# A change to a kernel

A Trainium2 kernel in raw Bass. Each change is traced through the code before it is run; then its result is given, and at the end why.

## The inputs

From the reference program:

~~~python
D_MODEL = 1024
BATCH = 1
SEQ = 1024
DEPTH = 1
DEC_BATCH = 8
DEC_SEQ = 4
PAST_LEN = 4096
PAGE_SIZE = 128
N_META = 16
POOL_WIDTH = D_MODEL // 2
POOL_WINDOWS = (2, 4, 8, 16)
POOL_GROUPS = len(POOL_WINDOWS)
POOL_GROUP_DIM = POOL_WIDTH // POOL_GROUPS
POOL_STATE = max(POOL_WINDOWS) - 1
HEAD_DIM = 64
N_HEADS = (D_MODEL // 2) // HEAD_DIM
N_KV_HEADS = 2
GROUP = N_HEADS // N_KV_HEADS
WINDOW = 128
ATTN_BLOCK = 128
ATTN_SCALE = HEAD_DIM ** -0.5
NUM_BUCKETS = 32
MAX_DISTANCE = 128
Q_DIM = N_HEADS * HEAD_DIM
KV_DIM = N_KV_HEADS * HEAD_DIM
OFF_Q = POOL_WIDTH
OFF_K = OFF_Q + Q_DIM
OFF_V = OFF_K + KV_DIM
OFF_GA = OFF_V + KV_DIM
OFF_GB = OFF_GA + D_MODEL
IN_DIM = OFF_GB + D_MODEL
PEER_HEADS = 8
N_KEYS = 128
N_EXPERTS = N_KEYS * N_KEYS
PEER_TOPK = 16
PEER_QDIM = 256
PEER_HALF = PEER_QDIM // 2
PEER_BLOCK = 128
ALPHA = (2 * DEPTH) ** 0.25
BETA = (8 * DEPTH) ** -0.25
LN_EPS = 1e-5
kernel_name = 'hybrid_pool_swa_peer_step'
_drawn_inputs = setup_inputs
def setup_inputs(seed: int = 0) -> dict:
    key = jax.random.key(seed)
    ks = jax.random.split(key, 24)
    nrm = lambda k, shape, scale: jax.random.normal(k, shape, jnp.float32) * scale
    w_cache = min(WINDOW, PAST_LEN)
    return {
        'x_prompt': nrm(ks[0], (BATCH, SEQ, D_MODEL), 1.0),
        'x_sample': nrm(ks[1], (DEC_BATCH, DEC_SEQ, D_MODEL), 1.0),
        'cache_k': nrm(ks[2], (DEPTH, DEC_BATCH, w_cache, N_KV_HEADS, HEAD_DIM), 1.0),
        'cache_v': nrm(ks[3], (DEPTH, DEC_BATCH, w_cache, N_KV_HEADS, HEAD_DIM), 1.0),
        'state_pool': nrm(ks[4], (DEPTH, DEC_BATCH, POOL_STATE, POOL_WIDTH), 1.0),
        'meta_tokens': nrm(ks[5], (N_META, D_MODEL), 1.0),
        'rel_bias_table': nrm(ks[6], (NUM_BUCKETS, N_HEADS), 0.5),
        'w_in': nrm(ks[7], (DEPTH, D_MODEL, IN_DIM), D_MODEL ** -0.5),
        'w_pool_mix': nrm(ks[8], (DEPTH, POOL_GROUPS, POOL_GROUP_DIM, POOL_GROUP_DIM), POOL_GROUP_DIM ** -0.5),
        'pool_scale': 1.0 + nrm(ks[9], (DEPTH, POOL_WIDTH), 0.1),
        'attn_sinks': nrm(ks[10], (DEPTH, N_HEADS), 1.0),
        'w_up_pool': nrm(ks[11], (DEPTH, POOL_WIDTH, D_MODEL), POOL_WIDTH ** -0.5),
        'w_up_attn': nrm(ks[12], (DEPTH, Q_DIM, D_MODEL), Q_DIM ** -0.5),
        'w_out': nrm(ks[13], (DEPTH, D_MODEL, D_MODEL), BETA * D_MODEL ** -0.5),
        'ln1_g': 1.0 + nrm(ks[14], (DEPTH, D_MODEL), 0.02),
        'ln1_b': nrm(ks[15], (DEPTH, D_MODEL), 0.02),
        'peer_w_query': nrm(ks[16], (DEPTH, D_MODEL, PEER_HEADS * PEER_QDIM), D_MODEL ** -0.5),
        'peer_sub_keys': nrm(ks[17], (DEPTH, PEER_HEADS, 2, N_KEYS, PEER_HALF), PEER_HALF ** -0.5),
        'peer_u': nrm(ks[18], (DEPTH, N_EXPERTS, D_MODEL), D_MODEL ** -0.5),
        'peer_v': nrm(ks[19], (DEPTH, N_EXPERTS, D_MODEL), BETA),
        'ln2_g': 1.0 + nrm(ks[20], (DEPTH, D_MODEL), 0.02),
        'ln2_b': nrm(ks[21], (DEPTH, D_MODEL), 0.02),
    }
def setup_inputs(seed=0):
    import zlib
    import numpy as np
    out = dict(_drawn_inputs(seed))
    spreads = {}
    factors = {'meta_tokens': 2.724, 'attn_sinks': 8.0, 'ln2_g': 2.948, 'ln2_b': 2.748}
    for name, (base, spread) in spreads.items():
        noise = np.random.default_rng([zlib.crc32(name.encode()), seed]).standard_normal(out[name].shape)
        drawn = base * np.exp(spread * noise) if base else spread * noise
        out[name] = __import__('jax').numpy.asarray(drawn.astype(out[name].dtype))
    for name, factor in factors.items():
        out[name] = (out[name] * factor).astype(out[name].dtype)
    return out
~~~

## The kernel

This version passes the check below. Parts that the changes do not touch are left out, as marked.

~~~python
from contextlib import ExitStack
from itertools import accumulate
import concourse.bass as bass
from concourse import mybir
F32 = mybir.dt.float32
I32 = mybir.dt.int32
U32 = mybir.dt.uint32
ALU = mybir.AluOpType
ACT = mybir.ActivationFunctionType
AX = mybir.AxisListType
P = 128
D = 1024
DC = D // P
SIZES = (1, 2, 2, 3)
GROUPS = len(SIZES)
BLK = max(SIZES)
# ... lines 17 to 35 left out
TOPK = 16
# ... lines 37 to 40 left out
WITH = 2
# ... lines 42 to 109 left out
class Clock:
    def __init__(self, g):
# ... lines 112 to 116 left out
        blocks = SIZES[g] + (g == WITH)
# ... lines 118 to 125 left out
        for pos in range(POS_OUT, POS_QRY):
            cost[pos] = blocks * P
        items = [("start", 0, 3.5 if g > 1 else 0)]
        for pos in ORDER[g][1 if g == 1 else 0:POS_QRY]:
            if pos == POS_GATE:
                items.append(("attention", 0, 0))
            if pos == POS_UP:
                items.append(("mix", wide / 2, 1.6 * self.q if g else 0))
# ... lines 134 to 136 left out
        items.append(("norm", 0, ((3.2 if g else 2.7) + 1.2 * blocks) * self.q))
# ... lines 138 to 153 left out
        if g == 0:
            back = self.place["norm"] - NORM0
# ... lines 156 to 162 left out
    def scores(self, k):
        if self.g:
            return self.query(k) + self.behind + 0.1
        return self.query(k) + (1.05 if k == 1 else 1.45 if k < AHEAD else 0.8)
    def norm(self):
        return self.place["norm"] + (1.0 if self.g else 0.3) * self.q
    def norm_of(self, b):
        return self.norm() + 1.0 * self.q * b
    def scaled(self, b):
        last = self.norm_of(SIZES[self.g] + (self.g == WITH) - 1)
# ... lines 173 to 175 left out
    def mixing(self):
        return self.place["mix"] if self.g else self.place[POS_GATE + 12] - 0.1
    def attention(self, i, f):
# ... lines 179 to 181 left out
        period = (self.place["mix"] - at - 0.5) / passes(self.g)
# ... lines 183 to 188 left out
CLOCKS = [Clock(g) for g in range(GROUPS)]
def group_of(b):
    return max(g for g in range(GROUPS) if FIRST[g] <= max(b, 0))
def plan_retrieval():
    plan = {}
    now = -100.0
    for n, b in enumerate(PEERS):
        g = group_of(b)
        plan[n] = []
        for k, (a, z) in enumerate(BY[n]):
            if n == 0:
                ready, step = ((-21.2, 0.6), (-2.4, 0.4), (3.2, 0.5), (10.5, 0.6), (19.2, 0.7))[k]
            elif b < 0:
                ready, step = now, 0.45
            elif b == FIRST[g]:
                ready, step = CLOCKS[g].scores(2 * z - 1) + 1.6, 0.5 * CLOCKS[g].q
# ... lines 205 to 211 left out
def plan_gates():
    out = []
    for n, b in enumerate(PEERS):
        if b < 0:
            spans = BY[n]
        elif n == 0:
            spans = BY[n]
        elif b == FIRST[group_of(b)]:
# ... lines 220 to 229 left out
def plan_sums():
# ... lines 231 to 238 left out
    for g in range(1, GROUPS):
# ... lines 240 to 242 left out
        blocks = SIZES[g] + (g == WITH)
# ... lines 244 to 248 left out
        for k in range(N_OUT):
            put(pe, t.unit(POS_OUT + k), 1.55 * blocks, 1.5)
        for k in range(len(STEPS[g])):
            put(pe, t.query(k), 8 * 0.0015 * wide + 0.26 * blocks)
# ... lines 253 to 260 left out
        for b in range(blocks):
            put(dve, t.norm_of(b), 4.0)
# ... lines 263 to 324 left out
JOIN = {ROWS34: RING,
        BIAS: BATCH * int(CLOCKS[-1].attention(passes(GROUPS - 1) - 1, 0.96) + MARGIN),
        ATT: BATCH * int(CLOCKS[-1].norm_of(BLK - 1) + MARGIN),
        XT: BATCH * int(CLOCKS[-1].scores(15) + MARGIN),
        WEIGHTS: BATCH * int(CLOCKS[-1].scores(15) + MARGIN) + 1}
# ... lines 330 to 347 left out
def interleave(*parts):
    heads = [[next(p), k, p] for k, p in enumerate(parts)]
# ... lines 350 to 359 left out
def layer_kernel(nc, xT, x_rows, xs_rows, w_a, w_q, uv, table, sinks, sink_rows, w_mix, pool_scale,
# ... lines 361 to 363 left out
    with ExitStack() as ctx:
# ... lines 365 to 370 left out
        iota = sb("iota", [P, TOPK])
# ... lines 372 to 389 left out
        moments = sb("moments", [P, BLK, 4])
# ... lines 391 to 395 left out
        idx = sb("idx", [P, LISTS, SLOTS], I32)
# ... lines 397 to 406 left out
        warm = sb("warm", [P, 1])
# ... lines 408 to 443 left out
        S = att[:, 0:1024]
# ... lines 445 to 473 left out
        ln1_var, ln1_std, x1_ready = sem("ln1_var"), sem("ln1_std"), sem("x1_ready")
# ... lines 475 to 506 left out
        def nth(g, b):
            return FIRST[g] + b + 1 + (1 if g > WITH else 0)
        def joined(g):
            return range(SIZES[g] + (g == WITH))
# ... lines 511 to 544 left out
        def _(sp):
# ... lines 546 to 566 left out
            def load_rows(g):
                for b in range(FIRST[g], FIRST[g] + SIZES[g]):
# ... lines 569 to 571 left out
                    elif n == 3:
# ... lines 573 to 619 left out
            def repeat_samples():
                sp.wait_ge(x1_ready, nth(WITH, SIZES[WITH]))
# ... lines 622 to 652 left out
        def _(pool):
            pool.wait_ge(early_out, 16 * EARLY_STORES)
            for n in range(len(PEERS)):
                for j in range(N_SLOTS[n]):
# ... lines 657 to 659 left out
                    for k, (h0, _) in enumerate(BY[n]):
# ... lines 661 to 671 left out
                    elif TILE[s] == BIAS:
                        hold(pool, max_ready, 2 * BLOCKS)
                    elif TILE[s] == ATT:
                        hold(pool, x1_ready, BLOCKS + 1)
                    elif TILE[s] == XT:
                        hold(pool, qry_ready, 16 * GROUPS)
                    elif TILE[s] == WEIGHTS:
# ... lines 679 to 684 left out
        def _(act):
            copy = ACT.Copy
            def constants():
                yield -900.0
                for dst, src in ((onehot[0:32], onehot_c), (lmask[0:HEADS], linemask_c), (tab[0:32], table),
                                 (sel[0:DSEQ], sel_c)):
                    act.dma_start(dst, src).then_inc(bias_in, 16)
                for dst, src in ((flip, flip_c), (ident[:, :], ident_c), (sink[:, :], sinks.partition_broadcast(P)),
                                 (pscale[:, :], pool_scale), (wmix, w_mix), (iota[:, :], iota_c),
                                 (ln2g[:, :], ln2_g.partition_broadcast(P)),
                                 (ln2b[:, :], ln2_b.partition_broadcast(P)), (sel4[:, :], sel4_c)):
                    act.dma_start(dst, src).then_inc(consts, 16)
            def experts():
                for n in range(len(PEERS)):
                    eye, width = (sel4, SAMP) if n == SAMPLES else (ident, P)
                    for m in range(BATCH0[n], BATCH0[n + 1]):
                        k = m % SMALL
                        yield m
                        act.wait_ge(dot_done, BATCH * (m + 1))
                        at = BATCH * m - SLOT0[n]
                        for e, (peer, a, _, _) in enumerate(GATES):
                            if peer == n and a * TOPK == at:
                                act.wait_ge(gate_ready, e + 1)
                        nc.scalar.activation(hgelu[:, k, :], hdot[:, k, :], ACT.Gelu)
                        act.drain()
                        for j in range(BATCH):
                            w = nc.scalar.activation(hw[:, k, j:j + 1], hgelu[:, k, j:j + 1], copy,
                                                     scale=gate[:, n % LISTS, at + j:at + j + 1])
                        w.then_inc(w_ready, 1)
                        act.drain()
                        for j in range(BATCH):
                            s = BATCH * m + j
                            if on_dve(s):
                                continue
                            r = pe_slots(s) - 1
                            if r >= DIAGS:
                                act.wait_ge(slot_free, r - DIAGS + 1)
                            nc.scalar.activation(diag[:, r % DIAGS, 0:width], eye[:, :], copy,
                                                 scale=hw[:, k, j:j + 1]).then_inc(diag_done, 1)
            def results():
                for n, b in enumerate(PEERS):
                    rows = P if b >= 0 else SAMP
                    if n == len(PEERS) - 1:
                        yield BATCH0[n + 1] + 0.2
                        nc.scalar.activation(warm[:, :], iota[:, 1:2], ACT.Sqrt)
                    yield BATCH0[n + 1] + 3.0
                    act.wait_ge(ln2_var, n + 1)
                    nc.scalar.activation(moments2[0:rows, 2:3], moments2[0:rows, 1:2], ACT.Sqrt).then_inc(ln2_std, 1)
                    yield BATCH0[n + 1] + 7
                    act.wait_ge(y_ready, n + 1)
                    dst, src = (y_prompt[b], row_of(b)) if b >= 0 else (y_sample, x1s)
                    if n < len(PEERS) - 1:
                        act.dma_start(dst, src).then_inc(y_out[n % ROWS], 16)
                        continue
                    act.dma_start(dst[:, 0:512], src[:, 0:512]).then_inc(y_out[n % ROWS], 16)
                    act.wait_ge(y_ready, n + 2)
                    act.dma_start(dst[:, 512:1024], src[:, 512:1024]).then_inc(y_out[n % ROWS], 16)
            def softmaxes():
                for k, (n, a, z, at) in enumerate(GATES):
                    yield at + 1.2
                    e = gate[:, n % LISTS, a * TOPK:z * TOPK]
                    act.wait_ge(gmax_ready, k + 1)
                    nc.scalar.activation(e, e, ACT.Exp).then_inc(gexp_done, 1)
            def position_bias():
                yield CLOCKS[0].unit(POS_POOL + 1) + 1.1
                for n in range(2):
                    act.wait_ge(bias_ps, n + 1)
                    nc.scalar.activation(bias[:, 4 * n:4 * n + 4, :].rearrange("p h j -> p (h j)"), wide[n][:, :],
                                         copy).then_inc(bias_sb, 1)
            def projections(g):
                t = CLOCKS[g]
                cz, w = cols(g), SIZES[g] * P
                for pos in range(PROJ):
# ... lines 758 to 775 left out
                    elif pos == POS_V:
# ... lines 777 to 780 left out
                    elif pos < POS_Q:
# ... lines 782 to 787 left out
                    elif pos < POS_GATE:
# ... lines 789 to 805 left out
                act.wait_ge(pt_ready, k + 1)
                if k:
                    act.wait_ge(o_ready, k)
                nc.scalar.activation(PT, wide[1][:, :], copy).then_inc(pt_evac, 1)
                yield t.attention(i, 0.96)
                act.wait_ge(o_ready, k + 1)
                rows = slice(HD * kv, HD * kv + HD)
                nc.scalar.activation(qT[rows, :, first_col(g) + b * P:first_col(g) + (b + 1) * P],
                                     wide[0][rows, 0:512].rearrange("p (c n) -> p c n", c=4), copy)\
                    .then_inc(o_evac, 1)
            def sample_attention():
                n = passes(0)
                yield CLOCKS[0].attention(n, 0.37)
                act.wait_ge(s_max, 1)
                for k in range(2):
                    nc.scalar.activation(sS[:, k, :], sS[:, k, :], ACT.Exp, bias=sSmall[:, 2 + k:3 + k],
                                         accum_out=sSmall[:, 4 + k:5 + k])
                nc.scalar.activation(sSmall[:, 6:8], sSmall[:, 6:8], ACT.Exp).then_inc(s_exp, 1)
                yield CLOCKS[0].attention(n, 0.71)
                for k in range(2):
                    act.wait_ge(s_pt, k + 1)
                    nc.scalar.activation(sPT[:, k, 0:256], wide[1][:, k * 512:k * 512 + 256], copy)
                    nc.scalar.activation(sPT[0:SAMP, k, 256:384], wide[1][0:SAMP, k * 512 + 256:k * 512 + 384],
                                         copy).then_inc(s_pt_evac, 1)
                yield CLOCKS[0].query(4) - 0.5
                act.wait_ge(s_o, 1)
                for kv in range(2):
                    rows = slice(HD * kv, HD * kv + HD)
                    for c in range(HPK):
                        src = acc[rows, 0:P].rearrange("p (s c i) -> p s c i", s=SEQS, c=HPK)[:, :, c, :]
                        nc.scalar.activation(qT[rows, c, 0:SAMP].rearrange("p (s i) -> p s i", s=SEQS), src, copy)\
                            .then_inc(s_o_evac, 1)
            def mix(g):
                yield CLOCKS[g].mixing() + (1.2 * CLOCKS[g].q if g else 0.3)
                act.wait_ge(mix_done, g + 1)
                act.wait_ge(consts, 16 * N_CONSTS)
# ... lines 842 to 855 stand in the diff
                    act.wait_ge(xt_ready, nth(g, b))
                    if g == 0:
                        nc.scalar.activation(x_of(0)[:, 0:4, X0:X0 + P], wide[0][:, 0:512].rearrange("p (c n) -> p c n", c=4),
                                             copy).then_inc(xt_evac, 1)
                    elif b < SIZES[g]:
                        a = x0(g) + b * P
                        nc.scalar.activation(x_of(g)[:, :, a:a + P],
                                             row_bank(g, b).rearrange("p (c n) -> p c n", c=DC), copy)\
                            .then_inc(xt_evac, 1)
                    else:
                        nc.scalar.activation(x_of(g)[:, :, META:X0],
                                             pj[0][:, 0:DC * SAMP].rearrange("p (c n) -> p c n", c=DC), copy)\
                            .then_inc(xt_evac, 1)
            def queries(g):
                for k, (u, b0, bz) in enumerate(STEPS[g]):
                    yield CLOCKS[g].query(k) + (CLOCKS[g].behind if g or k < AHEAD else 0.45)
                    act.wait_ge(qry_ready, STEP0[g] + k + 1)
                    nc.scalar.activation(qyT[:, k % 2, l0_of(g):first_col(g) + bz * P], pj[k % 2][:, c0_of(g):cols(g)],
                                         copy).then_inc(qry_evac, 1)
            def scores(g):
                for k, (u, b0, bz) in enumerate(STEPS[g]):
                    yield CLOCKS[g].scores(k) + (1.2 if g else 0.1 if k == 1 else 0.65 if k < AHEAD else 0.35)
                    act.wait_ge(sc_ready, STEP0[g] + k + 1)
                    ps = bank(k)
                    if g == WITH:
                        q = u // 4
                        nc.scalar.activation(scores_at(g, -1, u % 4 * 4)[SAMP * q:SAMP * (q + 1)],
                                             ps[SAMP * q:SAMP * (q + 1), 256:384], copy)
# ... lines 884 to 892 stand in the diff
        def _(pe):
            mm = nc.tensor.matmul
            def unit_in(g, pos):
                u = TURN[g, pos]
                pe.wait_ge(w_in_sem[BUFFER[u]], 16 * USES[u])
                return unit_tile(g, pos).rearrange("p (c n) -> p c n", c=DC)
            def chunk(ps, w, g, c0, part):
                n = DC // 2
                for c in range(n * part, n * part + n):
                    m = mm(ps[:, c0:cols(g)], w[:, c, :], x_of(g)[:, c, c0:], start=(c == 0), stop=(c == DC - 1))
                return m
            def experts():
                for n in range(len(PEERS)):
                    width = SAMP if n == SAMPLES else P
                    first, last = SLOT0[n], SLOT0[n + 1] - 1
                    for m in range(BATCH0[n], BATCH0[n + 1]):
                        yield m + 0.6
                        for s in range(BATCH * m, BATCH * m + BATCH):
                            if on_dve(s):
                                continue
                            if s == first and n:
                                pe.wait_ge(acc_read, n)
                            if s == 0:
                                pe.wait_ge(s_o_evac, 8)
                            r = pe_slots(s) - 1
                            hold(pe, diag_done, r + 1)
                            for c in range(2):
                                k = mm(acc[0:width, c * 512:(c + 1) * 512], diag[:, r % DIAGS, 0:width],
                                       slot(s)[:, D + c * 512:D + (c + 1) * 512],
                                       start=(s == first), stop=(s == last - 1 and n != SAMPLES))
                                if s == SLOT0[-1] - 2 and c == 0:
                                    k.then_inc(half_done, 1)
                            k.then_inc(slot_free, 1)
                    if n == SAMPLES:
                        hold(pe, accv_ready, 1)
                        for c in range(2):
# ... lines 929 to 931 left out
            def position_bias():
                yield CLOCKS[0].unit(POS_K) - 0.5
                pe.wait_ge(built, 1)
                pe.wait_ge(bias_in, 4 * 16)
                mm(acc[0:HEADS, 0:384], tab[0:32], onehot[0:32], start=True, stop=True).then_inc(line_ps, 1)
                yield CLOCKS[0].unit(POS_POOL + 1) + 0.9
                pe.wait_ge(consts, 16 * N_CONSTS)
                pe.wait_ge(line_ld, 16)
                for n in range(4):
                    m = mm(wide[n // 2][:, (n % 2) * 512:(n % 2) * 512 + 512], flip, att[:, n * 512:(n + 1) * 512],
                           start=True, stop=True)
                    if n % 2:
                        m.then_inc(bias_ps, 1)
                yield CLOCKS[0].unit(POS_POOL + 3) + 0.7
                pe.wait_ge(bias_sb, 2)
                for h in range(HEADS):
                    m = mm(acc[:, 512:512 + WIN + DSEQ], sel[0:DSEQ, h, :], bias[0:DSEQ, h, 0:WIN + DSEQ],
                           start=(h == 0), stop=(h == HEADS - 1))
                m.then_inc(sbias_ps, 1)
            def projections(g):
                t = CLOCKS[g]
                for pos in range(PROJ):
                    yield t.unit(pos)
                    ps = pj[pos % 2]
                    if pos == POS_K:
# ... lines 957 to 959 left out
                        elif g:
# ... lines 961 to 966 left out
                    if pos == POS_V:
                        parts = [(ps[:, b * P:(b + 1) * P], x0(g) + b * P, x0(g) + (b + 1) * P) for b in range(SIZES[g])]
                        if g == 0:
                            parts += [(ps[0:SAMP, 256:384], META, X0), (ps[0:META, 384:512], 0, META)]
                        for out, a, z in parts:
# ... lines 972 to 980 left out
            def attention(g, i):
# ... lines 982 to 990 left out
                elif g:
# ... lines 992 to 1016 left out
            def sample_attention():
# ... lines 1018 to 1041 left out
                yield CLOCKS[0].scores(1) + 0.05
# ... lines 1043 to 1054 left out
            def merged(g):
# ... lines 1056 to 1087 left out
                for k in range(N_OUT):
# ... lines 1089 to 1095 left out
                    for b in joined(g):
# ... lines 1097 to 1099 left out
                        if b == 0 and len(joined(g)) > 1:
# ... lines 1101 to 1111 left out
            def turns(g):
                t = CLOCKS[g]
                for b in joined(g):
                    yield t.turn(b)
                    pe.wait_ge(x1_ready, nth(g, b))
# ... lines 1117 to 1124 left out
            def queries(g):
                for k, (u, b0, bz) in enumerate(STEPS[g]):
                    yield CLOCKS[g].query(k)
                    hold(pe, xt_evac, nth(g, bz - 1) + (g == WITH))
                    if g == 0 and k == 0:
                        pe.wait_ge(proj_evac, PROJ + 1)
                    if k >= 2:
                        pe.wait_ge(qry_evac, STEP0[g] + k - 1)
                    w = unit_in(g, POS_QRY + u)
                    chunk(pj[k % 2], w, g, c0_of(g), 0)
                    if g == 0 and k == 0:
                        hold(pe, xt_half, 1)
                    yield CLOCKS[g].query(k) + (0.5 * CLOCKS[g].q if g or k < AHEAD else 0.3)
                    chunk(pj[k % 2], w, g, c0_of(g), 1).then_inc(qry_ready, 1)
            def scores(g):
                for k, (u, b0, bz) in enumerate(STEPS[g]):
                    yield CLOCKS[g].scores(k)
                    pe.wait_ge(qry_evac, STEP0[g] + k + 1)
                    if k >= 4:
                        pe.wait_ge(sc_evac, STEP0[g] + k - 3)
                    keys = wring[:, BUFFER[TURN[g, POS_QRY + u]], D:D + P]
                    ps = bank(k)
                    if g == WITH:
                        q = u // 4
                        mm(ps[SAMP * q:SAMP * (q + 1), 256:384], qyT[:, k % 2, 0:SAMP], keys, start=True, stop=True)
                    for b in range(b0, bz):
                        m = mm(ps[:, b * P:(b + 1) * P], qyT[:, k % 2, first_col(g) + b * P:first_col(g) + (b + 1) * P],
                               keys, start=True, stop=True)
                    m.then_inc(sc_ready, 1)
            parts = [experts(), position_bias(), sample_attention()]
            for g in range(GROUPS):
                parts += [projections(g), merged(g), turns(g), queries(g), scores(g)]
                parts += [attention(g, i) for i in range(passes(g))]
            interleave(*parts)
        @block.vector
        def _(dve):
            V = nc.vector
            def fence():
                dve.drain()
            def experts():
                for n in range(len(PEERS)):
                    x = xb[:, n % ROWS, :]
                    for m in range(BATCH0[n], BATCH0[n + 1]):
                        k = m % SMALL
                        yield m
                        if m == BATCH0[SAMPLES]:
                            dve.wait_ge(x4_in, 16 * (QUARTERS - 1))
                        if m >= SMALL:
                            dve.wait_ge(w_ready, m - SMALL + 1)
                        for j in range(BATCH):
                            s = BATCH * m + j
                            u = slot(s)[:, 0:D]
                            dve.wait_ge(gathered[TILE[s]], 16 * USE[s])
                            V.tensor_tensor_reduce(u, u, x, 1.0, 0.0, ALU.mult, ALU.add, hdot[:, k, j:j + 1])\
                                .then_inc(dot_done, 1)
            def sums():
                for n in range(len(PEERS)):
                    for m in range(BATCH0[n], BATCH0[n + 1]):
                        yield m + 1.02
                        s = BATCH * m + BATCH - 1
                        if on_dve(s):
                            dve.wait_ge(w_ready, m + 1)
                            fence()
                            V.scalar_tensor_tensor(acc_v[:, :], slot(s)[:, D:2 * D],
                                                   hw[:, m % SMALL, BATCH - 1:BATCH],
                                                   acc_v[:, :], ALU.mult, ALU.add).then_inc(vslot_free, 1)
                    if n == SAMPLES:
                        dve.drain().then_inc(accv_ready, 1)
            def open_sum(n):
                share = ALPHA / QUARTERS if n == SAMPLES else ALPHA
                V.tensor_scalar(acc_v[:, :], xb[:, n % ROWS, :], share, None, ALU.mult)
            def last_result(n):
                x, halves = xb[:, n % ROWS, :], (slice(0, 512), slice(512, 1024))
                for k, cs in enumerate(halves):
# ... lines 1199 to 1203 left out
                    V.tensor_tensor(x[:, cs], acc[:, cs], acc_v[:, cs], ALU.add)
# ... lines 1205 to 1209 left out
                V.tensor_scalar(moments2[:, 1:2], moments2[:, 1:2], EPS, None, ALU.add).then_inc(ln2_var, 1)
                V.scalar_tensor_tensor(x, x, moments2[:, 0:1], ln2g[:, :], ALU.subtract, ALU.mult)
# ... lines 1212 to 1214 left out
                for cs in halves:
                    V.scalar_tensor_tensor(x[:, cs], x[:, cs], moments2[:, 3:4], ln2b[:, cs], ALU.mult, ALU.add)\
                        .then_inc(y_ready, 1)
            def results():
                yield -21.5
                open_sum(0)
                for n in range(len(PEERS)):
# ... lines 1222 to 1232 left out
                    else:
                        dve.wait_ge(slot_free, pe_slots(SLOT0[n + 1] - 1))
                        fence()
                        V.tensor_tensor(x, acc[:, :], acc_v[:, :], ALU.add).then_inc(acc_read, 1)
# ... lines 1237 to 1248 left out
                    V.tensor_scalar(mom[:, 1:2], mom[:, 1:2], EPS, None, ALU.add).then_inc(ln2_var, 1)
                    V.scalar_tensor_tensor(x, x, mom[:, 0:1], ln2g[0:rows], ALU.subtract, ALU.mult)
# ... lines 1251 to 1254 left out
                    V.scalar_tensor_tensor(x, x, mom[:, 3:4], ln2b[0:rows], ALU.mult, ALU.add).then_inc(y_ready, 1)
            def setup():
                yield -900.0
                V.memset(moments[:, :, :], 1.0)
# ... lines 1259 to 1261 left out
                V.tensor_tensor(line[0:HEADS], acc[0:HEADS, 0:384], lmask[0:HEADS], ALU.add).then_inc(line_sb, 1)
# ... lines 1263 to 1266 left out
                for t in range(2):
                    for n in range(2):
                        V.tensor_tensor(sBias[:, t, n * WIN:(n + 1) * WIN], acc[:, 512:512 + WIN],
                                        sMask[:, t, n * WIN:(n + 1) * WIN], ALU.add)
                    m = V.tensor_tensor(sBias[:, t, 256:288].rearrange("p (s i) -> p s i", s=SEQS),
                                        acc[:, 512 + WIN:512 + WIN + DSEQ].unsqueeze(1).to_broadcast([P, SEQS, DSEQ]),
                                        sMask[:, t, 256:288].rearrange("p (s i) -> p s i", s=SEQS), ALU.add)
                m.then_inc(sbias_sb, 1)
            def pool_windows(g):
                at = CLOCKS[g].unit(POS_Q) + 1.6
                n = HIST + SIZES[g] * P
                for c in range(4):
# ... lines 1279 to 1283 left out
                    for k in range(c + 1):
                        w = 2 ** k
                        V.tensor_tensor(dst[:, 2 * w - 1:n], src[:, 2 * w - 1:n], src[:, w - 1:n - w], ALU.add)
                        fence()
                        src, dst = dst, (t2 if dst is t1 else t1)
                    V.scalar_tensor_tensor(pooled[:, c, first_col(g):first_col(g) + n - HIST], src[:, HIST:n], 1.0 / 2 ** (c + 1),
                                           poolT[:, c, HIST:n], ALU.mult, ALU.subtract)
                    fence()
                if g == 0:
                    yield CLOCKS[0].attention(2, 0.47) + 1.0
                    e = PSTATE + DSEQ
                    for c in range(4):
                        src, dst = sPool[:, c], sT1
                        for k in range(c + 1):
                            w = 2 ** k
                            V.tensor_tensor(dst[:, :, 2 * w - 1:e], src[:, :, 2 * w - 1:e], src[:, :, w - 1:e - w],
                                            ALU.add)
                            fence()
                            src, dst = dst, (sT2 if dst is sT1 else sT1)
                        V.scalar_tensor_tensor(pooled[:, c, 0:SAMP].rearrange("p (s i) -> p s i", s=SEQS),
                                               src[:, :, PSTATE:e], 1.0 / 2 ** (c + 1), sPool[:, c, :, PSTATE:e],
                                               ALU.mult, ALU.subtract)
                        fence()
                V.tensor_copy(poolT[:, :, 0:HIST], poolT[:, :, n - HIST:n]).then_inc(pool_ready, 1)
            def attention(g, i):
# ... lines 1309 to 1316 left out
                if g == 0 and b == 0:
# ... lines 1318 to 1321 left out
                    V.scalar_tensor_tensor(s4[:, :, 0:META], r4[:, :, 0:META], SCALE, b4[:, :, P - META:P],
                                           ALU.mult, ALU.add)
                    V.scalar_tensor_tensor(s4[:, :, P:], r4[:, :, P:], SCALE, b4[:, :, P:], ALU.mult, ALU.add)
                else:
                    V.scalar_tensor_tensor(s, sc, SCALE, bi, ALU.mult, ALU.add)
# ... lines 1327 to 1332 left out
                V.tensor_scalar(nm, mx, -1.0, None, ALU.mult)
# ... lines 1334 to 1336 left out
                V.tensor_tensor(den, den, sk, ALU.add)
# ... lines 1338 to 1340 left out
                V.tensor_tensor(s.rearrange("p (h j) -> p h j", h=HPK), s.rearrange("p (h j) -> p h j", h=HPK),
                                den.unsqueeze(2).to_broadcast([P, HPK, 256]), ALU.mult).then_inc(p_ready, 1)
# ... lines 1343 to 1349 left out
            def sample_attention():
                count = passes(0)
                yield CLOCKS[0].attention(1, 0.28) + 0.1
                dve.wait_ge(proj_evac, POS_GATE)
                for s in range(SEQS):
                    m = V.tensor_copy(sQ[:, s // 2, 16 * (s % 2):16 * (s % 2) + 16].rearrange("p (c i) -> p c i", c=HPK),
                                      qT[:, :, DSEQ * s:DSEQ * s + DSEQ])
                m.then_inc(sq_ready, 1)
                mx, nm, den, sk = sSmall[:, 0:2], sSmall[:, 2:4], sSmall[:, 4:6], sSmall[:, 6:8]
                yield CLOCKS[0].attention(count, 0.23)
                dve.wait_ge(s_score, 1)
                for t in range(2):
                    V.scalar_tensor_tensor(sS[:, t, :], acc[:, t * 512:t * 512 + 288], SCALE, sBias[:, t, :],
                                           ALU.mult, ALU.add)
                fence()
                V.tensor_reduce(mx, sS, AX.X, ALU.max)
                fence()
                V.tensor_tensor(mx, mx, sSink, ALU.max)
                fence()
                V.tensor_scalar(nm, mx, -1.0, None, ALU.mult)
                V.tensor_tensor(sk, sSink, mx, ALU.subtract).then_inc(s_max, 1)
                yield CLOCKS[0].attention(count, 0.47)
                dve.wait_ge(s_exp, 1)
                V.tensor_tensor(den, den, sk, ALU.add)
                fence()
                V.reciprocal(den, den)
                fence()
                V.tensor_tensor(sS, sS, den.unsqueeze(2).to_broadcast([P, 2, 288]), ALU.mult).then_inc(s_p, 1)
            def merge(g):
                t = CLOCKS[g]
                c0, cz = c0_of(g), cols(g)
                for j in range(N_UP):
                    yield t.unit(POS_UP + j) + (t.behind if g else 1.3)
                    if g == 0 or 2 * j >= first_gates(g):
                        dve.wait_ge(proj_evac, g * PROJ + POS_GATE + 2 * j + 2)
                    dve.wait_ge(unit_done, done(g, POS_UP + j))
                    pa, pb = up_banks(j)
                    ga, gb = gates(g, 2 * j), gates(g, 2 * j + 1)
                    V.scalar_tensor_tensor(ga, ga, 1.0, pa[:, c0:cz], ALU.add, ALU.mult)
# ... lines 1389 to 1394 stand in the diff
                    x, rows = (row_of(FIRST[g] + b), P) if b < SIZES[g] else (x1s, SAMP)
                    ps = row_bank(g, b)
                    return x, (ps[:, 0:512], ps[:, 512:1024]), rows
                yield t.unit(POS_OUT + 4) + (1.8 if g else 1.2) * t.q
                dve.wait_ge(xr_in, 16 * (FIRST[g] + SIZES[g]))
                dve.wait_ge(unit_done, done(g, POS_OUT + 3))
                if g == WITH:
                    dve.wait_ge(xs_in, 16)
                for b in joined(g):
                    x, y, rows = halves(b)
                    V.scalar_tensor_tensor(x[:, 0:512], x[:, 0:512], 2 * ALPHA, y[0], ALU.mult, ALU.add)
                    fence()
                    yield t.unit(POS_OUT + 4) + ((2.0 if g else 1.6) + 0.5 * b) * t.q
                    V.bn_stats(stats[0:rows, b, 0:6], x[:, 0:512])
                for b in joined(g):
                    at = t.norm_of(b)
                    x, y, rows = halves(b)
                    st, mom = stats[0:rows, b], moments[0:rows, b]
                    yield at
                    if b == 0:
                        dve.wait_ge(ln1_in, g * 32 + 32)
                    dve.wait_ge(unit_done, done(g, POS_OUT + N_OUT - 1))
                    V.scalar_tensor_tensor(x[:, 512:1024], x[:, 512:1024], 2 * ALPHA, y[1], ALU.mult, ALU.add)
                    fence()
                    V.bn_stats(st[:, 6:12], x[:, 512:1024])
                    fence()
                    V.bn_aggr(mom[:, 0:2], st)
                    fence()
                    V.tensor_scalar(mom[:, 1:2], mom[:, 1:2], 4 * EPS, None, ALU.add).then_inc(ln1_var, 1)
                    V.scalar_tensor_tensor(x, x, mom[:, 0:1], ln1g[0:rows], ALU.subtract, ALU.mult)
                blocks = len(joined(g))
# ... lines 1426 to 1435 stand in the diff
            def first_half_turn():
                yield CLOCKS[0].turn(0) + 0.7
                dve.wait_ge(xt_ready, 1)
                V.tensor_copy(x_of(0)[:, 4:8, X0:X0 + P], wide[0][:, 512:1024].rearrange("p (c n) -> p c n", c=4))\
                    .then_inc(xt_half, 1)
            def first_ranks(a, z):
                scratch = big[:, 0:(z - a) * TOPK].rearrange("p (m a) -> p m a", a=TOPK)
                for c in range(2):
                    if c == 0:
                        V.tensor_scalar(jpart[:, a:z], bestj[:, 0, a:z], 4, None, ALU.logical_shift_right)
                    else:
                        V.tensor_scalar(jpart[:, a:z], bestj[:, 0, a:z], 15, None, ALU.bitwise_and)
                    fence()
                    V.tensor_copy(jf[:, a:z], jpart[:, a:z])
                    fence()
                    V.tensor_tensor(scratch, jf[:, a:z].unsqueeze(2).to_broadcast([P, z - a, TOPK]),
                                    iota[:, :].unsqueeze(1).to_broadcast([P, z - a, TOPK]), ALU.is_equal)
                    fence()
                    V.tensor_tensor(scratch, scratch, topf[:, 0, c, :].unsqueeze(1).to_broadcast([P, z - a, TOPK]),
                                    ALU.mult)
                    fence()
                    V.tensor_reduce(ipart[:, c, a:z], scratch, AX.X, ALU.add)
                    fence()
                return V.scalar_tensor_tensor(idx[:, 0, a:z], ipart[:, 0, a:z], float(P), ipart[:, 1, a:z],
                                              ALU.mult, ALU.add)
            def retrieval():
                for n, b in enumerate(PEERS):
                    g = WITH if b < 0 else group_of(b)
                    for part, (h0, hz) in enumerate(BY[n]):
                        at, step = RETRIEVAL[n][part]
                        count = hz - h0
                        sc = scores_at(g, -1, 0, 4) if b < 0 else scores_at(g, b - FIRST[g], 2 * h0, 2 * count)
                        last = len(STEPS[g]) if b < 0 else 2 * hz
                        js = slice(0, count * TOPK)
                        ks = slice(h0 * TOPK, hz * TOPK)
                        first = [(sc[:, k * P:(k + 1) * P], tops[:, k // 2, k % 2, :], topi[:, k // 2, k % 2, :])
# ... lines 1472 to 1476 left out
                        for v, top, _ in first:
# ... lines 1478 to 1484 left out
                        for v, top, _ in first:
# ... lines 1486 to 1488 left out
                        for v, top, _ in first:
# ... lines 1490 to 1496 left out
                        for k in range(count):
                            V.tensor_tensor(sc[:, k * 256:(k + 1) * 256].rearrange("p (a c) -> p a c", a=TOPK),
                                            tops[:, k, 0, :].unsqueeze(2).to_broadcast([P, TOPK, TOPK]),
                                            tops[:, k, 1, :].unsqueeze(1).to_broadcast([P, TOPK, TOPK]), ALU.add)
                        fence()
                        yield at + 6 * step
                        for v, top, _ in second:
# ... lines 1504 to 1525 left out
                        for v, top, _ in second:
                            V.match_replace(v, top[:, 0:8], v, NEG)
                        fence()
                        for v, top, _ in second:
# ... lines 1530 to 1539 left out
                        for c in range(2):
                            yield at + (9 + 2 * c) * step
                            if c == 0:
                                V.tensor_scalar(jpart[:, js], flat, 4, None, ALU.logical_shift_right)
# ... lines 1544 to 1548 left out
                            V.tensor_tensor(hot, jf[:, js].unsqueeze(2).to_broadcast([P, count * TOPK, TOPK]),
                                            iota[:, :].unsqueeze(1).to_broadcast([P, count * TOPK, TOPK]),
# ... lines 1551 to 1553 left out
                            V.tensor_tensor(hot4, hot4, topf[:, 0:count, c, :].unsqueeze(2)
                                            .to_broadcast([P, count, TOPK, TOPK]), ALU.mult)
                            fence()
                            V.tensor_reduce(ipart[:, c, js], hot, AX.X, ALU.add)
                            fence()
                        yield at + 13 * step
                        V.scalar_tensor_tensor(idx[:, n % LISTS, ks], ipart[:, 0, js], float(P), ipart[:, 1, js],
                                               ALU.mult, ALU.add).then_inc(idx_ready, 1)
            def softmaxes():
                for k, (n, a, z, at) in enumerate(GATES):
                    e = gate[:, n % LISTS, a * TOPK:z * TOPK].rearrange("p (h k) -> p h k", k=TOPK)
                    hs = slice(a, z)
                    count = z - a
                    yield at
                    V.tensor_tensor(e, bests[:, hs], bests[:, hs, 0:1].to_broadcast([P, count, TOPK]), ALU.subtract)\
                        .then_inc(gmax_ready, 1)
                    yield at + (2.4 if k else 11.4)
                    dve.wait_ge(gexp_done, k + 1)
                    V.tensor_reduce(gsum[:, hs], e, AX.X, ALU.add)
                    fence()
                    V.reciprocal(gsum[:, hs], gsum[:, hs])
                    fence()
                    V.tensor_tensor(e, e, gsum[:, hs].unsqueeze(2).to_broadcast([P, count, TOPK]), ALU.mult).then_inc(gate_ready, 1)
                    fence()
            parts = [experts(), sums(), results(), setup(), sample_attention(), first_half_turn(), retrieval(), softmaxes()]
            for g in range(GROUPS):
                parts += [pool_windows(g), carry(g), merge(g), norm1(g)]
                parts += [attention(g, i) for i in range(passes(g))]
            interleave(*parts)
def kernel(**inputs):
# ... lines 1584 to 1634 left out
    arrays = {
# ... lines 1636 to 1646 left out
        "iota": np.broadcast_to(np.arange(TOPK, dtype=np.float32), (P, TOPK)),
# ... lines 1648 to 1658 left out
    r = run_bass_kernel_spmd(nc, [data], core_ids=[0]).results[0]
# ... lines 1660 to 1666 left out
~~~

## The check

Each version is built for the chip and then run in the instruction-level simulator with its race detector on. The run must end, and the outputs must be finite and agree with the reference within bounds. A version can fail by a data race, a semaphore race, a deadlock, NaN or inf, wrong values, a read of memory that it has not written, or a refusal by the build. The simulator fills memory that was never written with NaN and refuses most reads of bytes that still belong to an earlier tile.

## Change 1, to the kernel above

~~~diff
--- before.py
+++ after.py
@@ -842,14 +842,12 @@
                 for c, ps in enumerate(mix_banks(g)):
                     nc.scalar.activation(pooled[:, c, l0_of(g):first_col(g) + SIZES[g] * P], ps, copy,
                                          scale=pscale[:, c:c + 1]).then_inc(mix_evac, 1)
-            def norm1(g):
-                blocks = len(joined(g))
-                if g == 0:
-                    yield CLOCKS[0].norm() - 0.1
-                    nc.scalar.activation(warm[:, :], iota[:, 1:2], ACT.Sqrt)
-                yield CLOCKS[g].norm_of(blocks - 1) + 0.4 * CLOCKS[g].q
-                act.wait_ge(ln1_var, nth(g, blocks - 1))
-                nc.scalar.activation(moments[:, 0:blocks, 2], moments[:, 0:blocks, 1], ACT.Sqrt).then_inc(ln1_std, 1)
+            def first_norm():
+                yield CLOCKS[0].norm() - 0.1
+                nc.scalar.activation(warm[:, :], iota[:, 1:2], ACT.Sqrt)
+                yield CLOCKS[0].norm_of(0) + 0.4
+                act.wait_ge(ln1_var, 1)
+                nc.scalar.activation(moments[:, 0:1, 2], moments[:, 0:1, 1], ACT.Sqrt).then_inc(ln1_std, 1)
             def x1_transposes(g):
                 for b in joined(g):
                     yield CLOCKS[g].turn(b) + (1.2 if g else 0.7) * CLOCKS[g].q
@@ -884,9 +882,9 @@
                     for b in range(b0, bz):
                         m = nc.scalar.activation(scores_at(g, b, u), ps[:, b * P:(b + 1) * P], copy)
                     m.then_inc(sc_evac, 1)
-            parts = [constants(), experts(), results(), softmaxes(), position_bias(), sample_attention()]
+            parts = [constants(), experts(), results(), softmaxes(), position_bias(), sample_attention(), first_norm()]
             for g in range(GROUPS):
-                parts += [projections(g), mix(g), norm1(g), x1_transposes(g), queries(g), scores(g)]
+                parts += [projections(g), mix(g), x1_transposes(g), queries(g), scores(g)]
                 parts += [attention(g, i) for i in range(passes(g))]
             interleave(*parts)
         @block.tensor
@@ -1389,6 +1387,20 @@
                     V.scalar_tensor_tensor(gb, gb, 1.0, pb[:, c0:cz], ALU.add, ALU.mult).then_inc(up_read, 1)
                     fence()
                     V.tensor_tensor(ga, ga, gb, ALU.add).then_inc(m_ready, 1)
+            def inverse_roots(v, t, y):
+                V.tensor_scalar(t.bitcast(I32), v.bitcast(I32), 1, None, ALU.logical_shift_right)
+                fence()
+                V.tensor_scalar(y.bitcast(I32), t.bitcast(I32), -1.0, float(0x5f3759df), ALU.mult, ALU.add)
+                fence()
+                for _ in range(3):
+                    V.tensor_tensor(t, y, v, ALU.mult)
+                    fence()
+                    V.tensor_tensor(t, t, y, ALU.mult)
+                    fence()
+                    V.tensor_scalar(t, t, -0.5, 1.5, ALU.mult, ALU.add)
+                    fence()
+                    V.tensor_tensor(y, y, t, ALU.mult)
+                    fence()
             def norm1(g):
                 t = CLOCKS[g]
                 def halves(b):
@@ -1426,10 +1438,12 @@
                 for b in joined(g):
                     yield t.scaled(b)
                     x, _, rows = halves(b)
-                    if b == 0:
-                        dve.wait_ge(ln1_std, g + 1)
+                    if b == 0 and g == 0:
+                        dve.wait_ge(ln1_std, 1)
                         V.reciprocal(moments[:, 0:blocks, 3], moments[:, 0:blocks, 2])
                         fence()
+                    elif b == 0:
+                        inverse_roots(moments[:, 0:blocks, 1], moments[:, 0:blocks, 2], moments[:, 0:blocks, 3])
                     V.scalar_tensor_tensor(x, x, moments[0:rows, b, 3:4], ln1b[0:rows], ALU.mult, ALU.add)\
                         .then_inc(x1_ready, 1)
                     fence()
~~~

### Trace

1. The diff, hunk by hunk.
- Hunk 1 (ACT): `norm1(g)` becomes `first_norm()`. It touches `warm`, `moments[:, 0:1, 1:3]`, `ln1_var` and `ln1_std`, for group 0 only.
- Hunk 2 (ACT): the parts list gains `first_norm()` once and loses `norm1(g)` per group.
- Hunk 3 (DVE): adds `inverse_roots(v, t, y)`, an integer seed and three Newton rounds.
- Hunk 4 (DVE): group 0 waits `ln1_std` for 1. Groups 1 to 3 call `inverse_roots` on columns 1, 2 and 3 of `moments`.

2. Semaphore counts. DVE increments `ln1_var` once per joined block: 1 for g=0, 2 for g=1, 3 for g=2 (two plus samples), 3 for g=3. `nth(0, 0)` = 0+0+1+0 = 1, so `act.wait_ge(ln1_var, 1)` is the old group 0 value. Only DVE increments it, so value 1 belongs to one increment. `ln1_std` is incremented once and awaited at 1. The waits for 2, 3 and 4 are gone with their increments, so no printed wait is stranded. `ln1_var` still rises to 9, which blocks nobody.

3. Does ACT still reach its Sqrt without a cycle? `first_norm` yields at `CLOCKS[0].norm() - 0.1`, then at `norm_of(0) + 0.4`. The old second time was `norm_of(0) + 0.4 * q`. If group 0's `q` differs from 1 the place moves, and `q` is set in unseen lines. DVE waits at `t.scaled(0)`, and its increment of `ln1_var` stands earlier in its own stream, at `norm_of(0)`. A cycle would need ACT to wait, before this Sqrt, on something after the scaling. The first such item is `x1_transposes(0)`, at `turn(0) + 0.7*q`, after the scaling in the plan. No cycle appears in the printed lines.

4. ACT against the later DVE writes. ACT reads `moments[:, 0:1, 1]` and writes column 2. DVE's group 1 writes to column 1, and its scratch in column 2, follow `dve.wait_ge(ln1_std, 1)` in program order. The increment rides on the Sqrt itself, so its completion covers both accesses. Group 0's reciprocal read of column 2 is followed by a fence. These overlaps close there.

5. Operands of the seed. `v` for g=1 is `moments[:, 0:2, 1]`: [128, 2], step 4 words; for g=2 and 3 it is [128, 3]. All are four-byte elements in SBUF, and a same-width bitcast keeps shape and step. The shift by 1 is a raw-bit operation and exact, as the Trainium skill says in its raw-bit mode section. The variance plus `4 * EPS` is positive, so the sign bit is 0. Immediate-scalar shifts also occur on `jpart`.

6. Does the fp32 ALU spoil the seed? For v=4.0 the bits are 0x40800000; the shift gives 0x20400000 = 541065216. Conversion to fp32 at that size errs by at most 16. The constant 1597463007 rounds by at most 64. The difference, about 1056397791, lies on a 64-step grid and below 2^31, so the int32 write does not overflow. An error near 100 in the bits is about 1e-5 relative, beneath the seed's own few per cent. Three rounds go roughly 3.4e-2, 1.8e-3, 5e-6, then fp32 rounding. Each round computes y(1.5 - 0.5vy²) in four operations, with fences between all dependent pairs. The value is therefore as good as Sqrt followed by reciprocal.

7. Unwritten rows. For g=2 the sample block uses rows 0 to 31 of block slot 2. `V.memset(moments[:, :, :], 1.0)` at -900 has filled the other 96 rows, so the full-partition call reads 1.0 and converges to 1. For g=3 slot 2 is rewritten on all rows. No NaN arises.

8. What does the first new instruction follow on DVE? The old path had an order through ACT: `ln1_var`, Sqrt, `ln1_std`. That order is now absent. The last block runs `V.tensor_scalar(mom[:, 1:2], mom[:, 1:2], 4 * EPS, None, ALU.add)`, then `V.scalar_tensor_tensor(x, x, mom[:, 0:1], ...)`, then `blocks = ...`, then `yield t.scaled(0)`, then the shift that reads column 1 of that same block. No `fence()` stands between them in `norm1`. The Trainium skill says that DRAIN after an instruction does not make a same-engine read-after-write safe, and that a semaphore or one intervening DVE operation removes the stale read measured. The scalar_tensor_tensor intervenes, but a race detector may still want a drain.

9. Can another part supply the drain? `yield t.scaled(b)` hands the queue over. `sums()` yields at every `m + 1.02` and calls `fence()` when `on_dve(s)` holds for the batch's last slot. `retrieval()` fences at nearly each of its stages, with steps near half a batch. Groups 1, 2 and 3 each need one such item between `norm_of(last)` and `scaled(0)`. Lines 173 to 175, which set `scaled`, are left out, as are `q` and `on_dve`. The norm item lasts (3.2 + 1.2*blocks)*q while the last norm starts blocks*q into it, so an interval of about one batch is plausible. This cannot be proved.

10. The rows `x`. The unfenced write of `x` by the last block is followed by the many fences inside `inverse_roots` before any scaling reads it. Column 3 is fenced after the last `tensor_tensor(y, y, t)`. PE's wait on `x1_ready` is unchanged.

11. Did the lost wait order anything else? DVE no longer learns ACT's progress at this point in groups 1 to 3. The printed expert path has its own order: `w_ready` guards `hdot`. The attention waits are partly left out, so nothing found there can be called a fault.

12. Weighing. Counts, operands, numerics and unwritten rows all close. The riskiest access is the shift's read of column 1 after the last block's EPS add. It would be a data race if no part fences in between, in any of three groups. The regular `fence()` in `sums()` and those in `retrieval()` are the lines likely to close it. The forecast is a narrow pass, with that race as the main alternative.

Verdict before the run: it passes the check (chance of passing: 56 in 100).

### Result

The version failed with a data race.

~~~text
RaceCondition: Single-core race (core 0)
READ(moments) without proper synchronization with prior op WRITE(moments) which is DVE instruction #647, but this READ is only synchronized with DVE instructions through #646.
Prior Instruction I-19415 : DVE TensorScalarPtr out=[dt.float32@moments_set+5:[[12, 128], [1, 1]]] in=[dt.float32@moments_set+5:[[12, 128], [1, 1]], 0.00004] op0=AluOpType.add reverse0=False op1=AluOpType.bypass reverse1=False apply_transpose=False is_tensor_scalar_addr=False is_scalar_tensor_tensor=False is_tensor_tensor_scan=False negate_second_output=False  update:S[ln1_var]++1
Current Instruction I-19422 : DVE TensorScalarPtr out=[dt.int32@moments_set+2:[[12, 128], [4, 2]]] in=[dt.int32@moments_set+1:[[12, 128], [4, 2]], 1] op0=AluOpType.logical_shift_right reverse0=False op1=AluOpType.bypass reverse1=False apply_transpose=False is_tensor_scalar_addr=False is_scalar_tensor_tensor=False is_tensor_tensor_scan=False negate_second_output=False 
~~~

## Trying a fix

Step 8 found it. DVE #647, I-19415, is the `4 * EPS` add at `moments` offset +5; I-19422 is the opening shift of `inverse_roots`, whose `[4, 2]` pattern from +1 includes +5. Group 1 is ordered only through #646, so a drain must precede the shift.

~~~diff
--- before.py
+++ after.py
@@ -1444,4 +1444,5 @@
                         fence()
                     elif b == 0:
+                        fence()
                         inverse_roots(moments[:, 0:blocks, 1], moments[:, 0:blocks, 2], moments[:, 0:blocks, 3])
                     V.scalar_tensor_tensor(x, x, moments[0:rows, b, 3:4], ln1b[0:rows], ALU.mult, ALU.add)\
~~~

The drain follows the yield and directly precedes the shift in groups 1, 2 and 3, so every block's `4 * EPS` add has finished, whatever parts ran between. It changes no count and waits on no other engine, so it adds no deadlock. The remaining risks are an ordering between ACT and DVE that the removed waits gave in left-out lines, and the seed's integer conversion. Both look small, so a pass is likely. Chance of passing: 77 in 100.

The patched version passed the check.

The pass confirms that a drain between the `4 * EPS` add and the shift closes the race in groups 1 to 3; the patched version was not run on a chip. The patch cures the fault and keeps the whole change. The drain could equally open `inverse_roots`.

## Why change 1 failed

The rule that decides the case, borne out by the message and the pass, is that a DVE read of what DVE wrote needs a drain or a semaphore after the write; program order alone does not count. Before the change `dve.wait_ge(ln1_std, g + 1)` gave that order, by way of ACT's Sqrt.

On a chip, harm is unlikely: the Trainium skill's vector page reports that one intervening DVE operation removes the measured stale read, and the `x` operation always intervenes. There page and checker differ.

The trace in hindsight. Step 8 found the exact pair and the lost ACT order. Step 9 then looked for help elsewhere, and step 12 built on it: "The regular `fence()` in `sums()` and those in `retrieval()` are the lines likely to close it." That assumed that another generator's drain would fall between the last EPS add and the shift in each of three groups. Nothing printed promises this. The `fence()` in `sums()` stands under `if on_dve(s)`, and no wait places a `fence()` of either part between the last EPS add and the shift. Inside `norm1`, the `bn_stats` and `bn_aggr` steps just before each have a `fence()` ahead of the read, while the new call had none. That should have outweighed the hope of a neighbour.

Step 6 has a small slip: fp32 spacing at 541065216 is 64, so conversion may err by 32, not 16. The example's own shifted value converts exactly, and the conclusion about the seed stands.

To carry over. When a change moves work from another engine onto the engine that produced its input, the removed semaphore round trip must be replaced, in that same stream and before the first read, by a drain or by a wait whose semaphore shows the write complete. A drain in an interleaved, unrelated part should not be counted on unless its place is shown.
